# A change to a kernel

A Trainium2 kernel in Tile. Each change is traced through the code before it is run; then its result is given, and at the end why.

## The inputs

From the reference program:

~~~python
D_MODEL = 1024
BATCH = 1
SEQ = 256
DEPTH = 1
MIX_DIM = D_MODEL
HEAD_DIM = 64
ATTN_DIM = MIX_DIM // 2
N_ATTN_HEADS = ATTN_DIM // HEAD_DIM
POOL_DIM = MIX_DIM - ATTN_DIM
POOL_WINDOWS = (2, 4, 8, 16)
N_POOL_GROUPS = len(POOL_WINDOWS)
POOL_GROUP_DIM = POOL_DIM // N_POOL_GROUPS
Q_BLOCK = 128
IN_DIM = POOL_DIM + 3 * ATTN_DIM + N_ATTN_HEADS
N_EXPERT_GROUPS = 4
EXPERTS_PER_GROUP = 8
TOP_K = 2
D_EXPERT = D_MODEL // 2
PLE_DIM = 256
EPS = 1e-6
kernel_name = "hybrid_pool_fox_hmoe_ple"
_drawn_inputs = setup_inputs
def setup_inputs(seed: int = 0) -> dict:
    key = jax.random.key(seed)
    ks = jax.random.split(key, 24)
    L, D, H = DEPTH, D_MODEL, N_ATTN_HEADS
    G, E, F = N_EXPERT_GROUPS, EXPERTS_PER_GROUP, D_EXPERT
    nrm = lambda k, shape, fan_in: jax.random.normal(k, shape, jnp.float32) * (fan_in ** -0.5)
    gain = lambda k, shape: 1.0 + 0.02 * jax.random.normal(k, shape, jnp.float32)
    return {
        "x": jax.random.normal(ks[0], (BATCH, SEQ, D), jnp.float32),
        "p": jax.random.normal(ks[1], (L, BATCH, SEQ, PLE_DIM), jnp.float32),
        "g_mix": gain(ks[2], (L, D)),
        "w_in": nrm(ks[3], (L, D, IN_DIM), D),
        "b_f": jnp.linspace(1.0, 4.0, H, dtype=jnp.float32)[None, :] + 0.1 * jax.random.normal(ks[4], (L, H), jnp.float32),
        "w_pool": nrm(ks[5], (L, N_POOL_GROUPS, POOL_GROUP_DIM, POOL_GROUP_DIM), POOL_GROUP_DIM),
        "s_pool": gain(ks[6], (L, POOL_DIM)),
        "w_out": nrm(ks[7], (L, MIX_DIM, D), MIX_DIM),
        "g_ffn": gain(ks[8], (L, D)),
        "w_grp": nrm(ks[9], (L, D, G), D),
        "b_grp": 0.01 * jax.random.normal(ks[10], (L, G), jnp.float32),
        "w_rt": nrm(ks[11], (L, D, G * E), D),
        "b_rt": 0.01 * jax.random.normal(ks[12], (L, G * E), jnp.float32),
        "w_e_gate": nrm(ks[13], (L, G, E, D, F), D),
        "w_e_up": nrm(ks[14], (L, G, E, D, F), D),
        "w_e_down": nrm(ks[15], (L, G, E, F, D), F),
        "g_ple": gain(ks[16], (L, D)),
        "w_ple_gate": nrm(ks[17], (L, D, D), D),
        "w_ple_proj": nrm(ks[18], (L, PLE_DIM, D), PLE_DIM),
        "g_final": gain(ks[19], (D,)),
    }
def setup_inputs(seed=0):
    import zlib
    import numpy as np
    out = dict(_drawn_inputs(seed))
    spreads = {}
    factors = {'s_pool': 2.706,
     'b_grp': 8.0,
     'b_rt': 17.559,
     'g_ple': 64.0,
     'g_final': 8.009,
     'g_ffn': 3.869}
    for name, (base, spread) in spreads.items():
        noise = np.random.default_rng([zlib.crc32(name.encode()), seed]).standard_normal(out[name].shape)
        drawn = base * np.exp(spread * noise) if base else spread * noise
        out[name] = __import__('jax').numpy.asarray(drawn.astype(out[name].dtype))
    for name, factor in factors.items():
        out[name] = (out[name] * factor).astype(out[name].dtype)
    return out
~~~

## The kernel

This version passes the check below. Parts that the changes do not touch are left out, as marked.

~~~python
from contextlib import ExitStack
import concourse.bass as bass
import concourse.tile as tile
from concourse import mybir
from concourse.masks import make_identity
from concourse._compat import with_exitstack
F32 = mybir.dt.float32
F32R = mybir.dt.float32r
BF = mybir.dt.bfloat16
I32 = mybir.dt.int32
U32 = mybir.dt.uint32
AF = mybir.ActivationFunctionType
ALU = mybir.AluOpType
AX = mybir.AxisListType
PSUM = bass.MemoryType.PSUM
# ... lines 16 to 21 stand in the diff
    nc = tc.nc
    T, D = 256, 1024
    HD = 64
    NE, CAP, GCAP = 32, 32, 128
    NP, NQ = NE // 2, NE // 4
    const = ctx.enter_context(tc.tile_pool(name="const", bufs=1))
    big = ctx.enter_context(tc.tile_pool(name="big", bufs=1))
    wk = ctx.enter_context(tc.tile_pool(name="wk", bufs=1))
    st = ctx.enter_context(tc.tile_pool(name="st", bufs=1))
    psA = ctx.enter_context(tc.tile_pool(name="psA", bufs=2, space=PSUM))
    psB = ctx.enter_context(tc.tile_pool(name="psB", bufs=4, space=PSUM))
    def acc(name):
        return psA.tile([128, 512], F32, tag="acc", name=name)
    def tb_(name):
        return psA.tile([128, 512], F32, tag="t", name=name)
    def bankB(name):
        return psB.tile([128, 512], F32, tag="b", name=name)
    def region(i, name, dt=F32):
        return big.tile([128, 2048], dt, tag=f"R{i}", name=name)
    def halves(ids, name, rows):
        ts = [big.tile([128, 1024], F32, tag=f"R{i}", name=f"{name}{z}")
              .rearrange("p (k c) -> p k c", k=rows // 2) for z, i in enumerate(ids)]
        return ts, lambda r: ts[r // (rows // 2)][:, r % (rows // 2), :]
    def quarter(i, name, dt=F32):
        return big.tile([128, 1024], dt, tag=f"Q{i}", name=name)
    X = big.tile([128, 2, D], F32, tag="X", name="X")
    x_v = x[0].rearrange("(b p) d -> p b d", p=128)
    win_v = w_in[0].rearrange("(p k) c -> p k c", k=8)
    def by_cols(i, name, c0):
        ws = []
        for ch in range(2):
            w = region(i + ch, f"{name}{ch}").rearrange("p (k c) -> p k c", k=8)
# ... lines 54 to 61 left out
    nc.sync.dma_start(X[:, 0, :], x_v[:, 0, :])
    nc.sync.dma_start(X[:, 1, :], x_v[:, 1, :])
    for k2 in range(4):
        load_v(k2)
    wf = quarter(3, "wf")[:, 0:64].rearrange("p (k c) -> p k c", k=8)
    nc.sync.dma_start(wf, win_v[:, :, 2048:2056])
    sprow = quarter(1, "sprow")[0:4, 0:128]
    nc.sync.dma_start(sprow, s_pool[0].rearrange("(g p) -> g p", p=128))
    w_u = by_cols(10, "w_u", 0)
    rows = const.tile([1, 44], F32, name="rows")
    nc.sync.dma_start(rows[:, 0:8], b_f)
    nc.sync.dma_start(rows[:, 8:12], b_grp)
    nc.sync.dma_start(rows[:, 12:44], b_rt)
    w_q = by_cols(12, "w_q", 512)
    BD = region(7, "BD")
# ... lines 77 to 90 left out
    w_o = []
    for mh in range(4):
        w = region(16 + mh, f"w_o{mh}").rearrange("p (m d) -> p m d", m=2)
        nc.sync.dma_start(w, wo_v[:, 2 * mh:2 * mh + 2, :])
        w_o.append(w)
    ident = const.tile([128, 128], F32, name="ident")
# ... lines 97 to 103 stand in the diff
            nc.vector.tensor_scalar(v, sa, EPS, None, op0=ALU.add)
        else:
            nc.vector.tensor_scalar(v, sa, EPS, sb, op0=ALU.add, op1=ALU.add)
        yield
        nc.vector.tensor_scalar(z.bitcast(I32), v.bitcast(I32), -0.5, float(0x5F3759DF), op0=ALU.mult, op1=ALU.add)
        yield
        nc.vector.scalar_tensor_tensor(w, z, z, v, op0=ALU.mult, op1=ALU.mult)
        yield
        nc.vector.scalar_tensor_tensor(w, w, -10.0 / 3.0, w, op0=ALU.add, op1=ALU.mult)
        yield
        nc.vector.scalar_tensor_tensor(z, w, 5.0, z, op0=ALU.add, op1=ALU.mult)
# ... lines 115 to 123 stand in the diff
            steps = [g for g in steps if next(g, run) is not run]
    def rsqrt(*args):
        run(rsqrt_steps(*args))
    def sumsq(dst, src, name):
        junk = wk.tile([128, src.shape[1]], BF, tag="b", bufs=2, name=name)
        return nc.scalar.activation(junk, src, AF.Square, scale=D ** -0.5, accum_out=dst)
    def split(dst, src, parts=1):
        a = src.shape[1] if len(src.shape) == 3 else 1
        hi, lo = (dst[:, z * 1024:(z + 1) * 1024].rearrange("p (a b) -> p a b", a=a) for z in range(2))
        if a == 1:
            hi, lo = hi[:, 0, :], lo[:, 0, :]
        for i in range(parts):
            n = src.shape[1] // parts
            r = slice(i * n, (i + 1) * n)
            nc.scalar.copy(hi[:, r], src[:, r])
            nc.vector.tensor_tensor(lo[:, r], src[:, r], hi[:, r].bitcast(F32), op=ALU.subtract)
        return hi, lo
# ... lines 141 to 143 left out
    POOL_ORDER = (3, 2, 1, 0)
# ... lines 145 to 151 left out
    def split_upto(n):
        while nsplit[0] < min(n, len(pieces)):
            i = nsplit[0]
            nm, src = pieces[i]
            ready[nm] = split(region(2 + i % 3, "sp_" + nm, F32R), src, 2 if i == 0 else 1)
# ... lines 157 to 160 left out
    nc.gpsimd.affine_select(triu, ones, pattern=[[1, 128]], compare_op=ALU.is_ge, fill=0.0,
# ... lines 162 to 164 left out
    nc.gpsimd.affine_select(negm, negm, pattern=[[-1, 128]], compare_op=ALU.is_ge, fill=NEG,
# ... lines 166 to 168 left out
    for s in range(4):
        nc.vector.tensor_reduce(rsel[:, s:s + 1], id4[:, :, s, :], axis=AX.XY, op=ALU.add)
# ... lines 171 to 174 left out
    for i in range(2):
        for s in range(4):
            o = 4 * i + 8 * s
            nc.vector.tensor_reduce(hsel[:, i, s:s + 1], ident[:, o:o + 100:33], axis=AX.X, op=ALU.add)
# ... lines 179 to 197 left out
    for g, w in enumerate(WINDOWS):
        nc.gpsimd.tensor_scalar(ramp[:, g, :], ramp[:, g, :], float(w), None, op0=ALU.min)
    nc.vector.reciprocal(ramp, ramp)
    for g, w in enumerate(WINDOWS):
# ... lines 202 to 205 left out
    aTh = region(0, "aTh", F32R).rearrange("p (k t) -> p k t", k=8)
# ... lines 207 to 215 left out
    def x_split(ats, tb, kh, eng=nc.vector):
# ... lines 217 to 264 left out
    U = big.tile([128, 1024], F32, tag="R5b", name="U").rearrange("p (m t) -> p m t", m=4)
    for tb in range(2):
# ... lines 267 to 276 left out
    for tb in range(2):
# ... lines 278 to 284 left out
    def feature_block(nm, m):
        ps = bankB(f"ps_{nm}{m}")
# ... lines 287 to 291 left out
    def evacuate(ps, dst, m, scl=1.0):
# ... lines 293 to 295 left out
    def pool_group(g):
        u, src = U[:, g, :], U[:, g, :]
        for lv in range(g + 1):
            n = 1 << lv
            dst = BD[:, 512 + 256 * (lv % 2):768 + 256 * (lv % 2)]
            nc.gpsimd.tensor_copy(dst[:, 0:n], src[:, 0:n])
            nc.gpsimd.tensor_tensor(dst[:, n:T], src[:, n:T], src[:, 0:T - n], op=ALU.add)
            src = dst
        nc.gpsimd.tensor_tensor(src[:, 0:16], src[:, 0:16], ramp[:, g, :], op=ALU.mult)
        nc.gpsimd.tensor_scalar(src, src, 1.0 / WINDOWS[g], None, op0=ALU.mult)
        nc.gpsimd.tensor_tensor(u, src, u, op=ALU.subtract)
    def pool_map(g):
        ps = bankB(f"ps_y{g}")
# ... lines 309 to 312 left out
    ps = [feature_block("u", POOL_ORDER[i]) for i in range(2)]
# ... lines 314 to 316 left out
    for tb in range(2):
# ... lines 318 to 329 left out
    for tb in range(2):
# ... lines 331 to 334 left out
    for tb in range(2):
# ... lines 336 to 342 left out
    ps = feature_block("u", POOL_ORDER[2])
# ... lines 344 to 347 left out
    ps = feature_block("u", POOL_ORDER[3])
# ... lines 349 to 355 left out
    ps = feature_block("q", 0)
# ... lines 357 to 369 left out
        nc.vector.tensor_scalar(cpart, clo, lo, one, op0=ALU.mult, op1=ALU.add)
        nc.vector.scalar_tensor_tensor(c, chi, hi, cpart, op0=ALU.mult, op1=ALU.add)
# ... lines 372 to 374 left out
    for m in range(1, 4):
        ps = feature_block("q", m)
# ... lines 377 to 380 left out
    def scores(hp):
        S = [acc(f"S{2 * hp + s}") for s in range(2)]
        for c0, n, q0 in ((0, 128, 0), (128, 256, 128)):
            for s in range(2):
                hs = slice(64 * s, 64 * s + 64)
# ... lines 386 to 390 left out
            for s in range(2):
                r, i = (2 * hp + s) % 4, hp // 2
                rs = slice(32 * r, 32 * r + 32)
# ... lines 394 to 431 left out
        for c0, ps_, first, last in ((0, (0, 0), True, True), (128, (0, 1), True, False),
                                     (128, (1, 2), False, True)):
# ... lines 434 to 441 left out
    def out_proj(m, tbs=(0, 1), dhs=(0, 1)):
# ... lines 443 to 445 left out
        for tb in tbs:
            ts = slice(tb * 128, (tb + 1) * 128)
            l = (cTh[m // 4][:, m % 4, ts], cTl[m // 4][:, m % 4, ts])
            for dh in dhs:
                ds = slice(dh * 512, (dh + 1) * 512)
# ... lines 451 to 454 left out
    for m in range(4):
        ps = feature_block("k", m)
# ... lines 457 to 489 left out
    orr0 = wk.tile([128, 2, 128], F32, tag="c1", name="or0")
# ... lines 491 to 494 left out
    def add_mixed(tb, dh, eng=nc.vector):
        xs = X[:, tb, dh * 512:(dh + 1) * 512]
# ... lines 497 to 604 left out
    xgs, sws = {}, {}
    xgs[0] = quarter(0, "xg0").rearrange("p (k s) -> p k s", k=8)
    first_gain(range(4))
    for tb in range(2):
# ... lines 609 to 613 left out
    for tb in range(2):
# ... lines 615 to 637 left out
    def token_places():
        for tb in range(2):
# ... lines 640 to 645 left out
        for tb in range(2):
# ... lines 647 to 651 left out
        nc.vector.tensor_reduce(cmx[:, 0:1], pct[:, 0:32], axis=AX.X, op=ALU.max)
        nc.vector.tensor_reduce(cmx[:, 1:2], pct[:, 32:36], axis=AX.X, op=ALU.max)
# ... lines 654 to 658 left out
        nc.vector.tensor_scalar(ovi, most[0:1, :], float(CAP), None, op0=ALU.is_gt)
# ... lines 660 to 663 left out
        for tb in range(2):
# ... lines 665 to 669 left out
    queue = [("8a", "8b"), ("9a", "9b"), 10, 11, 12, 13, 14, 15, 0, 1, 7, 16, 17, 6, 18, 19, 2, 3, 4, ("5a", "5b")]
    def stream(name, src):
        i = queue.pop(0)
        rows = src.shape[1]
        if isinstance(i, tuple):
            ts, row = halves(i, name, rows)
            for z, t in enumerate(ts):
                nc.sync.dma_start(t, src[:, z * rows // 2:(z + 1) * rows // 2, :])
            return i, row
        w = region(i, name).rearrange("p (k c) -> p k c", k=rows)
        nc.sync.dma_start(w, src)
        return i, lambda r: w[:, r, :]
    def whole_region():
        return queue.pop(next(n for n, i in enumerate(queue) if not isinstance(i, tuple)))
    first = [None, None]
    def load_first(z):
        t = quarter(3 - z, f"w_first{z}").rearrange("p (k f) -> p k f", k=2)
        nc.sync.dma_start(t, wg_v[0, :, 2 * z:2 * z + 2, :])
        first[z] = t
    def load_last():
        gu, dn, used = {}, {}, []
        for j in range(2):
# ... lines 692 to 696 left out
            for h in range(2):
                part = wd_v[e, :, :, 512 * h:512 * h + 512] if j else wd_v[e, :, 2 * h:2 * h + 2, :]
                dn[j, h] = stream(f"wd{e}{h}", part)[1]
        queue.extend(used)
        return gu, dn
    def load_pair(pi):
# ... lines 703 to 706 left out
        for kh in range(2):
            for nm, v in (("g", wg_v), ("u", wu_v)):
                for j, e in enumerate(es):
# ... lines 710 to 717 left out
        for ch in range(2):
            for j, e in enumerate(es):
                i, dn[j, ch] = stream(f"wd{e}{ch}", wd_v[e, :, 2 * ch:2 * ch + 2, :])
                used.append(i)
        if pi == 0:
            used[0:2] = [("8a", "9a"), ("8b", "9b")]
        queue.extend(used)
        return gu, dn
# ... lines 726 to 732 stand in the diff
        for tb in range(2):
            nc.vector.tensor_scalar(pg_[:, tb, :], place1, place[:, tb, g:g + 1], None, op0=ALU.is_equal)
        return pg_
    def compact(g):
        pg_ = in_group(g)
        pa = tb_(f"aux{g}p")
        for tb in range(2):
            nc.tensor.matmul(pa[:, 0:19], lhsT=pg_[:, tb, :], rhs=aux[:, tb, g, :], start=tb == 0, stop=tb == 1)
        auxc[g] = st.tile([128, 19], F32, tag="auxc", bufs=2, name=f"auxc{g}")
        nc.vector.tensor_copy(auxc[g], pa[:, 0:19])
        Xc[g] = xrows[:, (g % 2) * 1024:(g % 2 + 1) * 1024]
        for dh in range(2):
            px = tb_(f"xc{g}{dh}")
            ds = slice(dh * 512, (dh + 1) * 512)
            for tb in range(2):
                nc.tensor.matmul(px, lhsT=pg_[:, tb, :], rhs=X[:, tb, ds], start=tb == 0, stop=tb == 1)
            nc.scalar.copy(Xc[g][:, ds], px)
    def row_numbers(g):
        rowi[g] = st.tile([128, 1], I32, name=f"rowi{g}")
        free = small(g)[:, 0:1]
        nc.vector.tensor_scalar(free, auxc[g][:, 1:2], -1.0, 1.0, op0=ALU.mult, op1=ALU.add)
        nc.vector.scalar_tensor_tensor(rowi[g], free, past, auxc[g][:, 0:1], op0=ALU.mult, op1=ALU.add)
    def one_hots(q):
        a, e = auxc[q // 2], 11 + 4 * (q % 2)
        oo = wk.tile([128, 2, 128], F32, tag="c1", name=f"oq{q}")
# ... lines 758 to 762 left out
    def gather(q, kh, orr):
        if q not in xgs:
            xgs[q] = quarter((0, 2)[q % 2], f"xg{q}").rearrange("p (k s) -> p k s", k=8)
        pg = tb_(f"pgx{q}{kh}")
        for k4 in range(4):
            nc.tensor.matmul(pg[:, k4 * 128:(k4 + 1) * 128], lhsT=Xc[q // 2][:, 4 * kh + k4::8], rhs=orr,
                             start=True, stop=True)
        nc.vector.tensor_tensor(xgs[q][:, 4 * kh:4 * kh + 4, :], pg.rearrange("p (k t) -> p k t", k=4),
                                gf[:, 4 * kh:4 * kh + 4, None].to_broadcast([128, 4, 128]), op=ALU.mult)
    def scatter_weights(q, oq):
        oc = wk.tile([128, 128], F32, tag="c2", name=f"oc{q}")
        e = 3 + 4 * (q % 2)
        nc.vector.tensor_tensor(oc.rearrange("p (e s) -> p e s", e=4), oq.rearrange("p (e s) -> p e s", e=4),
                                auxc[q // 2][:, e:e + 4, None].to_broadcast([128, 4, 32]), op=ALU.mult)
        pw = tb_(f"sw{q}p")
        nc.tensor.transpose(pw[:, 0:128], oc, ident)
        sws[q] = wk.tile([128, 128], F32, tag="k", bufs=3, name=f"sw{q}")
        nc.scalar.copy(sws[q], pw[:, 0:128])
    pair_w = load_pair(0)
    def gate_up(pi, kh, gu, pg):
        xg = xgs[pi // 2]
        for k in range(4 * kh, 4 * kh + 4):
            for c in range(4):
                j = c % 2
                sl = 64 * (pi % 2) + 32 * j
                nc.tensor.matmul(pg[32 * c:32 * c + 32, :], lhsT=xg[:, k, sl:sl + 32],
                                 rhs=gu["gu"[c // 2], j, kh](k % 4), start=k == 0, stop=k == 7,
                                 tile_position=(0, 32 * c))
    def hidden(pi, pg):
        act = wk.tile([128, 512], F32, tag="a", bufs=3, name=f"act{pi}")
# ... lines 793 to 795 left out
    def hidden_transposes(pi, act):
        pa = tb_(f"pa{pi}")
# ... lines 798 to 800 left out
        at = wk.tile([128, 4, 64], F32, tag="b", bufs=2, name=f"at{pi}")
        nc.vector.tensor_copy(at, pa[:, :256].rearrange("p (c s) -> p c s", c=4))
        return at
    def down(pi, act, dn, between=None):
# ... lines 805 to 807 left out
        pd = acc(f"pd{pi}")
        for c in range(4):
            for gI in range(4):
                j, dh = gI % 2, gI // 2
                nc.tensor.matmul(pd[32 * gI:32 * gI + 32, :], lhsT=at[:, c, 32 * j:32 * j + 32],
                                 rhs=dn[j, c // 2](c % 2)[:, dh * 512:(dh + 1) * 512],
                                 start=c == 0, stop=c == 3, tile_position=(0, 32 * gI))
        return pd
    def stack(pi, pd, ys):
        rs = slice(64 * (pi % 2), 64 * (pi % 2) + 64)
        nc.scalar.copy(ys[rs, 0:512], pd[0:64, :])
        nc.vector.tensor_copy(ys[rs, 512:1024], pd[64:128, :])
    Ys = {}
    def scatter(q, ys):
        g, last = q // 2, q == NQ - 2
        if q % 2 == 0:
            Ys[g] = [bankB(f"Y{g}{dh}") for dh in range(2)]
        for dh in range(2):
            nc.tensor.matmul(Ys[g][dh], lhsT=sws[q], rhs=ys[:, dh * 512:(dh + 1) * 512],
                             start=q % 2 == 0, stop=q % 2 == 1 or last)
    def load_embedding():
        p_in = wk.tile([128, 2, 256], F32, tag="b", bufs=2, name="p_in")
        nc.sync.dma_start(p_in, p[0, 0].rearrange("(b p) e -> p b e", p=128))
        i, wpp = stream("wpp", w_ple_proj[0].rearrange("(k p) c -> p k c", p=128))
        queue.append(i)
        return p_in, wpp
    def embedding(p_in, wpp):
        psp = tb_("ps_p")
# ... lines 836 to 839 left out
        pT = wk.tile([128, 2, T], F32, tag="a", bufs=3, name="pT")
        nc.vector.tensor_copy(pT, psp.rearrange("p (k t) -> p k t", k=2))
        for i in range(4):
            ps = tb_(f"pp{i}")
            for k in range(2):
                nc.tensor.matmul(ps, lhsT=pT[:, k, (i // 2) * 128:(i // 2 + 1) * 128],
                                 rhs=wpp(k)[:, (i % 2) * 512:(i % 2 + 1) * 512], start=k == 0, stop=k == 1)
            nc.scalar.copy(PP[:, i // 2, (i % 2) * 512:(i % 2 + 1) * 512], ps)
# ... lines 848 to 851 left out
    p0, p1 = queue[0:8], queue[8:20]
    queue[0:20] = p1[0:4] + p0[0:4] + p1[4:8] + p0[4:8] + p1[8:12]
    pgs0 = [acc(f"pg{pi}") for pi in range(2)]
# ... lines 855 to 858 left out
        for tb in range(2):
# ... lines 860 to 867 left out
    yss = {0: quarter(1, "ys0")}
    pd = down(0, act0, pws[0][1])
    act1 = hidden(1, pgs0[1])
    stack(0, pd, yss[0])
    pd = down(1, act1, pws[1][1])
    xrows = region(whole_region(), "xrows")
    compact(0)
    oq, orr = one_hots(0)
    scatter_weights(0, oq)
    oq, orr = one_hots(1)
    stack(1, pd, yss[0])
    for kh in range(2):
# ... lines 880 to 885 stand in the diff
        q, k = m // 2, m % 2
        return slice(256 * q + k, 256 * (q + 1), 2)
    def last_gain():
        nc.gpsimd.dma_start(gfB[0:1, :], g_final.rearrange("(o d) -> o d", o=1))
        pgs_ = [tb_(f"gfb{dh}") for dh in range(2)]
# ... lines 891 to 897 stand in the diff
            nc.vector.tensor_add(xs, xs, Ys[g][dh])
    def half_norm(g):
        half_squares(g)
        half_root(g)
    def half_squares(g, dhs=range(2)):
        for dh in dhs:
            sumsq(small(g)[:, 1 + dh:2 + dh], Xc[g][:, dh * 512:(dh + 1) * 512], f"sq3{g}{dh}")
# ... lines 905 to 911 stand in the diff
    def turn(g, mh):
        hT = fins[g][:, 0:1024].rearrange("p (m t) -> p m t", m=8)
        pt = tb_(f"ht{g}{mh}")
        for m4 in range(4):
            nc.tensor.transpose(pt[:, m4 * 128:(m4 + 1) * 128], Xc[g][:, chunk2(4 * mh + m4)], ident)
        nc.vector.tensor_tensor(hT[:, 4 * mh:4 * mh + 4, :], pt.rearrange("p (m t) -> p m t", m=4),
                                gpm[:, 4 * mh:4 * mh + 4, None].to_broadcast([128, 4, 128]), op=ALU.mult)
        hTs[g] = hT
    def z_direct(g, ms):
        n = 4 if g == LG else 2
        if g not in Z:
            Z[g] = [bankB(f"Z{g}{i}") for i in range(n)]
        c = 1024 // n
        for m in ms:
            for i in range(n):
                nc.tensor.matmul(Z[g][i][:, 0:c], lhsT=hTs[g][:, m, :], rhs=wpg[m // 2](m % 2)[:, c * i:c * i + c],
                                 start=m == 0, stop=m == 7 and g != LG)
    def embedding_rows(g, dh):
        if dh == 0:
            ings[g] = in_group(g)
            PPc[g] = fins[g][:, 1024:2048]
        ds = slice(dh * 512, (dh + 1) * 512)
        pp = tb_(f"ppc{g}{dh}")
# ... lines 935 to 954 stand in the diff
                                     bounds_check=T - 1, oob_is_err=False)
    def dense_path():
        tD = region(r_ht, "tD").rearrange("p (k t) -> p k t", k=8)
        for tb in range(2):
            for kh in range(2):
                pt = tb_(f"td{tb}{kh}")
                for k4 in range(4):
                    nc.tensor.transpose(pt[:, k4 * 128:(k4 + 1) * 128], X[:, tb, 4 * kh + k4::8], ident)
                nc.vector.tensor_copy(tD[:, 4 * kh:4 * kh + 4, tb * 128:(tb + 1) * 128],
                                      pt.rearrange("p (k t) -> p k t", k=4))
        dgd = wk.tile([128, 2, 128], F32, tag="c0", name="dgd")
        prd = tb_("prd")
        for tb in range(2):
            nc.vector.tensor_scalar(dgd[:, tb, :], ident, r2[:, tb:tb + 1], None, op0=ALU.mult)
            nc.tensor.matmul(prd[:, tb * 128:(tb + 1) * 128], lhsT=ones, rhs=dgd[:, tb, :], start=True, stop=True)
        rbd = wk.tile([128, T], F32, tag="c1", name="rbd")
# ... lines 971 to 975 left out
        with tc.For_i(0, NE, 1) as e:
            aD = [wk.tile([128, 2, T], F32, tag="b", bufs=2, name=f"aD{z}") for z in range(2)]
            for c in range(4):
                ph = [acc(f"ph{c}{j}") for j in range(2)]
                for j in range(2):
                    wgu = quarter(1 + j, f"wgu{c}{j}").rearrange("p (k f) -> p k f", k=8)
                    nc.gpsimd.dma_start(wgu, wgu_v[j][bass.ds(e, 1), :, :, c * 128:(c + 1) * 128]
# ... lines 983 to 990 left out
            nc.vector.tensor_copy(cc, comb[:, :, bass.ds(e, 1)].rearrange("p b o -> p (b o)"))
            for dh in range(2):
                pdd = [tb_(f"pdd{dh}{tb}") for tb in range(2)]
                for c in range(4):
                    wdc = wk.tile([128, 512], F32, tag="a", bufs=3, name=f"wdc{dh}{c}")
                    nc.gpsimd.dma_start(wdc, wd_v[bass.ds(e, 1), :, c, dh * 512:(dh + 1) * 512]
# ... lines 997 to 1000 left out
                for tb in range(2):
                    xs = X[:, tb, dh * 512:(dh + 1) * 512]
                    nc.vector.scalar_tensor_tensor(xs, pdd[tb], cc[:, tb:tb + 1], xs, op0=ALU.mult, op1=ALU.add)
        hD = region(r_ht, "hD").rearrange("p (m t) -> p m t", m=8)
        for tb in range(2):
            for mh in range(2):
                pt = tb_(f"hd{tb}{mh}")
                for m4 in range(4):
                    nc.tensor.transpose(pt[:, m4 * 128:(m4 + 1) * 128], X[:, tb, chunk2(4 * mh + m4)], ident)
                nc.vector.tensor_tensor(hD[:, 4 * mh:4 * mh + 4, tb * 128:(tb + 1) * 128],
                                        pt.rearrange("p (m t) -> p m t", m=4),
                                        gpm[:, 4 * mh:4 * mh + 4, None].to_broadcast([128, 4, 128]), op=ALU.mult)
        sD = st.tile([128, 2, 4], F32, name="sD")
        for tb in range(2):
# ... lines 1015 to 1021 stand in the diff
                zD = acc(f"zd{tb}{dh}")
                for m in range(8):
                    nc.tensor.matmul(zD, lhsT=hD[:, m, tb * 128:(tb + 1) * 128], rhs=wpg[m // 2](m % 2)[:, ds],
                                     start=m == 0, stop=m == 7)
                sg = wk.tile([128, 512], F32, tag="a", bufs=3, name=f"sgd{tb}{dh}")
                nc.scalar.activation(sg, zD, AF.Tanh, scale=rD[:, 0:1])
# ... lines 1028 to 1034 stand in the diff
                                               op1=ALU.mult)
        nc.gpsimd.dma_start(out[0].rearrange("(b p) d -> p b d", p=128), X)
    def new_quad(q):
        oqs[q] = one_hots(q)
    oqs = {}
    yTs, zls, ysl, zsl = {}, {}, {}, {}
    def half_of(pi):
        return slice(64 * (pi % 2), 64 * (pi % 2) + 64)
    def gained(pi):
        yTs[pi] = wk.tile([128, 8, 64], F32, tag="a", bufs=3, name=f"yT{pi}")
        pt = tb_(f"yt{pi}")
        rs = half_of(pi)
        for m in range(8):
            nc.tensor.transpose(pt[:, m * 64:(m + 1) * 64], yss[pi // 2][rs, chunk2(m)], ident[rs, rs])
        nc.vector.tensor_tensor(yTs[pi], pt.rearrange("p (m s) -> p m s", m=8),
                                gpm[:, :, None].to_broadcast([128, 8, 64]), op=ALU.mult)
    def z_rows(pi, ms=range(8)):
        if ms[0] == 0:
            zls[pi] = acc(f"zl{pi}")
        for m in ms:
            for dh in range(2):
                nc.tensor.matmul(zls[pi][64 * dh:64 * dh + 64, :], lhsT=yTs[pi][:, m, :],
                                 rhs=wpg[m // 2](m % 2)[:, dh * 512:(dh + 1) * 512],
# ... lines 1058 to 1082 stand in the diff
        scatter(q, yss[q])
    todo = {pi: [[], [], [], []] for pi in range(2, NP - 1)}
    def plan(pi, *places):
        for have, new in zip(todo[pi], places):
            have.extend(new)
# ... lines 1088 to 1122 stand in the diff
            f()
    for pi in range(2, NP - 1):
        gu, dn = pair_w
        if pi == 2:
            PP = region(whole_region(), "PP").rearrange("p (b d) -> p b d", b=2)
            emb = load_embedding()
        if pi == 4:
            wpg = load_gate()
# ... lines 1131 to 1137 stand in the diff
            in_order.enter_context(tc.manual_schedule(engines=ordered))
# ... lines 1139 to 1146 stand in the diff
        act = hidden(pi, pg)
        fill(pi, 1)
        pd = down(pi, act, dn, lambda: fill(pi, 2))
        stack(pi, pd, yss[pi // 2])
        fill(pi, 3)
    pi, Q = NP - 1, NQ - 1
    gu, dn = pair_w
# ... lines 1154 to 1162 stand in the diff
        if kh == 0:
            pgs[j] = acc(f"pg{pi}{j}")
        for k in range(4 * kh, 4 * kh + 4):
            for c in range(4):
                nc.tensor.matmul(pgs[j][32 * c:32 * c + 32, 0:256], lhsT=xgs[Q][:, k, rows_of(j)],
                                 rhs=gu["gu"[c // 2], j, kh](k % 4)[:, 256 * (c % 2):256 * (c % 2) + 256],
                                 start=k == 0, stop=k == 7, tile_position=(0, 32 * c))
    def hidden1(j):
        a = acts[j] = wk.tile([128, 256], F32, tag="a", bufs=3, name=f"act{pi}{j}")
        nc.scalar.activation(a[64:128, :], pgs[j][0:64, 0:256], AF.Silu)
        nc.vector.tensor_mul(a[64:128, :], a[64:128, :], pgs[j][64:128, 0:256])
    def hidden_transposes1(j):
        pa = tb_(f"pa{pi}{j}")
        for c in range(2):
            nc.tensor.transpose(pa[:, c * 64:(c + 1) * 64], acts[j][64:128, c * 128:(c + 1) * 128],
                                ident[64:128, 64:128])
# ... lines 1179 to 1206 stand in the diff
                             start=False, stop=False)
    def gained1(j, dh):
        if pi not in yTs:
            yTs[pi] = wk.tile([128, 8, 64], F32, tag="a", bufs=3, name=f"yT{pi}")
        pt = tb_(f"yt{pi}{j}{dh}")
        nc.tensor.transpose(pt[:, 0:128], wide[:, j, dh, :], ident)
        nc.vector.tensor_tensor(yTs[pi][:, 4 * dh:4 * dh + 4, 32 * j:32 * j + 32],
                                pt[:, 0:128].rearrange("p (m s) -> p m s", m=4),
                                gpm[:, 4 * dh:4 * dh + 4, None].to_broadcast([128, 4, 32]), op=ALU.mult)
    def z_rows1(j, ms):
        if ms[0] == 0:
            zl1[j] = acc(f"zl{pi}{j}")
        for m in ms:
            for g in range(4):
                nc.tensor.matmul(zl1[j][32 * g:32 * g + 32, 0:256], lhsT=yTs[pi][:, m, 32 * j:32 * j + 32],
                                 rhs=wpg[m // 2](m % 2)[:, 256 * g:256 * g + 256],
                                 start=m == 0, stop=m == 7, tile_position=(0, 32 * g))
    gate_up1(0, 0)
    z_direct(LG, (6, 7))
    gate_up1(0, 1)
    hidden1(0)
    z_rows(pi - 1, range(2))
    hidden_transposes1(0)
# ... lines 1230 to 1248 stand in the diff
    hidden1(1)
    z_scatter(range(2))
    hidden_transposes1(1)
# ... lines 1252 to 1277 stand in the diff
_OUTS = [((1, 256, 1024), 'float32')]
def kernel(**inputs):
    import numpy as _np
    import concourse.bacc as _bacc
    import concourse.tile as _tile
# ... lines 1283 to 1286 left out
    for name in _INS:
        a = _np.ascontiguousarray(inputs[name])
        arrays[f"in_{name}_dram"] = a
        args.append(nc.dram_tensor(f"in_{name}_dram", a.shape, _mybir.dt.from_np(a.dtype), kind="ExternalInput").ap())
    for i, (shape, dtype) in enumerate(_OUTS):
        dt = _mybir.dt.from_np(_np.dtype(dtype))
        args.append(nc.dram_tensor(f"out_{i}_dram", shape, dt, kind="ExternalOutput").ap())
# ... lines 1294 to 1297 left out
~~~

## The check

Each version is built for the chip and then run in the instruction-level simulator with its race detector on. The run must end, and the outputs must be finite and agree with the reference within bounds. A version can fail by a data race, a semaphore race, a deadlock, NaN or inf, wrong values, a read of memory that it has not written, or a refusal by the build. The simulator fills memory that was never written with NaN and refuses most reads of bytes that still belong to an earlier tile. Tile gives a tile its slot at its first write; tiles of one tag take their slots in the order in which the code first writes them, while other ready work may be reordered; a deadlock over slots is found when the kernel is built.

## Change 1, to the kernel above

~~~diff
--- before.py
+++ after.py
@@ -16,6 +16,7 @@
 NEG = -1.0e30
 EPS = 1e-6
 WINDOWS = (2, 4, 8, 16)
+RAW = -27.0 / 1024.0
 @with_exitstack
 def layer_kernel(ctx, tc, x, p, g_mix, w_in, b_f, w_pool, s_pool, w_out, g_ffn, w_grp, b_grp,
                  w_rt, b_rt, w_e_gate, w_e_up, w_e_down, g_ple, w_ple_gate, w_ple_proj, g_final, out):
@@ -97,7 +98,7 @@
     make_identity(nc, ident)
     ones = const.tile([128, 128], F32, name="ones")
     nc.gpsimd.memset(ones, 1.0)
-    def rsqrt_steps(dst, sa, sb, name, times=1.0):
+    def rsqrt_steps(dst, sa, sb, name, raw=False):
         t = st.tile([128, 3], F32, tag="rs", bufs=3, name=name)
         v, w, z = (t[:, i:i + 1] for i in range(3))
         if sb is None:
@@ -115,9 +116,10 @@
         yield
         nc.vector.scalar_tensor_tensor(w, z, z, v, op0=ALU.mult, op1=ALU.mult)
         yield
-        nc.vector.scalar_tensor_tensor(z, w, -64.0 / 3.0, z, op0=ALU.add, op1=ALU.mult)
-        yield
-        nc.vector.tensor_scalar(dst, z, -27.0 / 1024.0 * times, None, op0=ALU.mult)
+        nc.vector.scalar_tensor_tensor(dst if raw else z, w, -64.0 / 3.0, z, op0=ALU.add, op1=ALU.mult)
+        if not raw:
+            yield
+            nc.vector.tensor_scalar(dst, z, RAW, None, op0=ALU.mult)
     def run(*steps):
         steps = list(steps)
         while steps:
@@ -726,7 +728,7 @@
     Xc, auxc, rowi, smalls = {}, {}, {}, {}
     def small(g):
         if g not in smalls:
-            smalls[g] = st.tile([128, 8], F32, name=f"small{g}")
+            smalls[g] = st.tile([128, 9], F32, name=f"small{g}")
         return smalls[g]
     def in_group(g):
         pg_ = wk.tile([128, 2, 128], F32, tag="c0", name=f"ing{g}")
@@ -880,6 +882,7 @@
         gather(1, kh, orr)
     scatter_weights(1, oq)
     gpm = gp.rearrange("p q k -> p (q k)")
+    nc.gpsimd.tensor_scalar(gpm, gpm, 0.5 * RAW, None, op0=ALU.mult)
     hTs, PPc, Z, r3, ings = {}, {}, {}, {}, {}
     LG = 3
     def chunk2(m):
@@ -891,7 +894,7 @@
         for dh in range(2):
             nc.tensor.matmul(pgs_[dh], lhsT=ones[0:1, :], rhs=gfB[0:1, dh * 512:(dh + 1) * 512], start=True, stop=True)
         for dh in range(2):
-            nc.scalar.copy(gfB[:, dh * 512:(dh + 1) * 512], pgs_[dh])
+            nc.scalar.activation(gfB[:, dh * 512:(dh + 1) * 512], pgs_[dh], AF.Copy, scale=RAW)
     def add_rows(g):
         for dh in range(2):
             xs = Xc[g][:, dh * 512:(dh + 1) * 512]
@@ -905,7 +908,7 @@
     def half_root(g):
         s = small(g)[:, 1:3]
         r3[g] = small(g)[:, 3:4]
-        rsqrt(r3[g], s[:, 0:1], s[:, 1:2], f"r3s{g}", 0.5)
+        rsqrt(r3[g], s[:, 0:1], s[:, 1:2], f"r3s{g}", True)
     def fin_tile(g):
         return (big.tile([128, 2048], F32, tag="X", name=f"fin{g}") if g == LG else region(r_ht, f"fin{g}"))
     fins = {}
@@ -935,20 +938,24 @@
         for tb in range(2):
             nc.tensor.matmul(pp, lhsT=ings[g][:, tb, :], rhs=PP[:, tb, ds], start=tb == 0, stop=tb == 1)
         nc.scalar.activation(PPc[g][:, ds], pp, AF.Copy, scale=0.5)
-    def finish(g, sg, o):
-        n = len(Z[g])
-        c = 1024 // n
+    def gates(g):
+        c = 1024 // len(Z[g])
+        for i, z in enumerate(Z[g]):
+            nc.scalar.activation(fins[g][:, c * i:c * i + c], z[:, 0:c], AF.Tanh, scale=r3[g])
+    def finish(g, o):
+        sg, n = fins[g][:, 0:1024], len(Z[g])
+        us = [slice(1024 // n * i, 1024 // n * (i + 1)) for i in range(n)]
         hs = [slice(dh * 512, (dh + 1) * 512) for dh in range(2)]
-        s4, r4 = small(g)[:, 4:6], small(g)[:, 6:7]
-        for i in range(n):
-            nc.scalar.activation(sg[:, c * i:c * i + c], Z[g][i][:, 0:c], AF.Tanh, scale=r3[g])
-        for dh in range(2):
-            nc.vector.scalar_tensor_tensor(sg[:, hs[dh]], sg[:, hs[dh]], 1.0, PPc[g][:, hs[dh]], op0=ALU.add,
-                                           op1=ALU.mult)
-            nc.vector.tensor_add(Xc[g][:, hs[dh]], Xc[g][:, hs[dh]], sg[:, hs[dh]])
-            sumsq(s4[:, dh:dh + 1], Xc[g][:, hs[dh]], f"sq4{g}{dh}")
+        s4, r4 = small(g)[:, 4:8], small(g)[:, 8:9]
+        for i, u in enumerate(us):
+            nc.vector.scalar_tensor_tensor(sg[:, u], sg[:, u], 1.0, PPc[g][:, u], op0=ALU.add, op1=ALU.mult)
+            nc.vector.tensor_add(Xc[g][:, u], Xc[g][:, u], sg[:, u])
+            sumsq(s4[:, i:i + 1], Xc[g][:, u], f"sq4{g}{i}")
         nc.vector.tensor_tensor(o[:, hs[0]], Xc[g][:, hs[0]], gfB[:, hs[0]], op=ALU.mult)
-        rsqrt(r4, s4[:, 0:1], s4[:, 1:2], f"r4s{g}")
+        if n == 4:
+            nc.vector.tensor_add(s4[:, 0:1], s4[:, 0:1], s4[:, 1:2])
+            nc.vector.tensor_add(s4[:, 0:1], s4[:, 0:1], s4[:, 2:3])
+        rsqrt(r4, s4[:, 0:1], s4[:, n - 1:n], f"r4s{g}", True)
         nc.scalar.activation(o[:, hs[0]], o[:, hs[0]], AF.Copy, scale=r4)
         nc.vector.scalar_tensor_tensor(o[:, hs[1]], Xc[g][:, hs[1]], r4, gfB[:, hs[1]], op0=ALU.mult, op1=ALU.mult)
         nc.gpsimd.indirect_dma_start(out[0], bass.IndirectOffsetOnAxis(ap=rowi[g].bitcast(U32), axis=0), o, None,
@@ -1015,7 +1022,7 @@
             for dh in range(2):
                 sumsq(sD[:, tb, dh:dh + 1], X[:, tb, dh * 512:(dh + 1) * 512], f"sqd{tb}{dh}")
             rD = st.tile([128, 2], F32, name=f"rD{tb}")
-            rsqrt(rD[:, 0:1], sD[:, tb, 0:1], sD[:, tb, 1:2], f"rd3{tb}", 0.5)
+            rsqrt(rD[:, 0:1], sD[:, tb, 0:1], sD[:, tb, 1:2], f"rd3{tb}", True)
             for dh in range(2):
                 ds = slice(dh * 512, (dh + 1) * 512)
                 xs = X[:, tb, ds]
@@ -1028,7 +1035,7 @@
                 nc.vector.scalar_tensor_tensor(sg, sg, 1.0, PP[:, tb, ds], op0=ALU.add, op1=ALU.mult)
                 nc.vector.scalar_tensor_tensor(xs, sg, 0.5, xs, op0=ALU.mult, op1=ALU.add)
                 sumsq(sD[:, tb, 2 + dh:3 + dh], xs, f"sqe{tb}{dh}")
-            rsqrt(rD[:, 1:2], sD[:, tb, 2:3], sD[:, tb, 3:4], f"rd4{tb}")
+            rsqrt(rD[:, 1:2], sD[:, tb, 2:3], sD[:, tb, 3:4], f"rd4{tb}", True)
             for dh in range(2):
                 ds = slice(dh * 512, (dh + 1) * 512)
                 nc.vector.scalar_tensor_tensor(X[:, tb, ds], X[:, tb, ds], rD[:, 1:2], gfB[:, ds], op0=ALU.mult,
@@ -1058,25 +1065,24 @@
                                  start=m == 0, stop=m == 7, tile_position=(0, 64 * dh))
         if ms[-1] == 7:
             stack(pi, zls[pi], zs)
-    swq = sw1 = w = zs = last_o = None
+    sw1 = zs = last_o = oq1 = None
     def last_slots():
-        nonlocal swq, sw1, w, zs, last_o
-        last = region(r_ht, "last")
-        zs, last_o = last[:, 0:1024], last[:, 1024:2048]
-        w = st.tile([128, 2], F32, name="w")
-        nc.vector.tensor_reduce(w[:, 0:1], sws[NQ - 1], axis=AX.X, op=ALU.add)
-        swq = wk.tile([128, 128], F32R, tag="k", bufs=3, name="swq")
-        nc.vector.tensor_scalar(swq, sws[NQ - 1], 0.0, None, op0=ALU.is_gt)
+        nonlocal oq1
         oq1 = wk.tile([128, 128], F32, tag="c0", name="oq1")
-        ps = tb_("sw1p")
         nc.vector.tensor_tensor(oq1.rearrange("p (g s) -> p g s", g=4),
                                 auxc[LG][:, 18:19, None].to_broadcast([128, 4, 32]),
                                 slot1[:, None, :].to_broadcast([128, 4, 32]), op=ALU.is_equal)
+        nc.vector.tensor_scalar(oq1, oq1, auxc[LG][:, 10:11], None, op0=ALU.mult)
+    def last_weights():
+        nonlocal sw1
+        ps = tb_("sw1p")
         nc.tensor.transpose(ps[:, 0:128], oq1, ident)
-        nc.tensor.matmul(ps[:, 128:129], lhsT=oq1, rhs=auxc[LG][:, 10:11], start=True, stop=True)
-        sw1 = wk.tile([128, 128], F32R, tag="c1", name="sw1")
+        sw1 = wk.tile([128, 128], F32, tag="c1", name="sw1")
         nc.scalar.copy(sw1, ps[:, 0:128])
-        nc.scalar.copy(w[:, 1:2], ps[:, 128:129])
+    def last_rows_home():
+        nonlocal zs, last_o
+        last = region(r_ht, "last")
+        zs, last_o = last[:, 0:1024], last[:, 1024:2048]
     def new_fin(g):
         fins[g] = fin_tile(g)
     def scatter_q(q):
@@ -1088,35 +1094,37 @@
     def zs_of(g, *ms):
         return [lambda m=m: z_direct(g, (m,)) for m in ms]
     def quad_rows(q):
-        return ([lambda: new_quad(q), lambda: gather(q, 0, oqs[q][1])], [lambda: gather(q, 1, oqs[q][1])],
-                [lambda: scatter_weights(q, oqs[q][0])])
+        return ([lambda: gather(q, 0, oqs[q][1])], [lambda: gather(q, 1, oqs[q][1]),
+                                                    lambda: scatter_weights(q, oqs[q][0])])
     def group_body(g):
-        plan(4 * g + 2, [lambda: scatter_q(2 * g), lambda: row_numbers(g)])
         if g < LG:
-            plan(4 * g + 3, [lambda: compact(g + 1)], *quad_rows(2 * g + 2))
+            plan(4 * g + 2, [lambda: scatter_q(2 * g), lambda: row_numbers(g)])
+            plan(4 * g + 3, [lambda: compact(g + 1), lambda: new_quad(2 * g + 2)], *quad_rows(2 * g + 2))
     def group_ends(g):
         p, e = 4 * g, g - 1
         rows = quad_rows(2 * g + 1)
-        plan(p, [lambda: scatter_q(2 * g - 1)], rows[0], rows[1] + [lambda: add_rows(e)],
-             rows[2] + [lambda: new_fin(e), lambda: turn(e, 0), lambda: turn(e, 1), lambda: half_norm(e)])
+        plan(p, [lambda: scatter_q(2 * g - 1), lambda: new_quad(2 * g + 1), lambda: add_rows(e)], rows[0], rows[1],
+             [lambda: e < LG - 1 and new_fin(e), lambda: turn(e, 0), lambda: turn(e, 1), lambda: half_norm(e)])
         emb2 = [lambda dh=dh: embedding_rows(e, dh) for dh in range(2)]
-        end = [lambda: finish(e, fins[e][:, 0:1024], fins[e][:, 1024:2048])]
-        if g == LG:
-            plan(p, [], [], [], zs_of(e, 0, 1))
-            plan(p + 1, zs_of(e, 2, 3, 4), zs_of(e, 5), zs_of(e, 6), zs_of(e, 7) + emb2 + end)
-        else:
+        end = [lambda: gates(e), lambda: finish(e, fins[e][:, 1024:2048])]
+        if g < LG:
             plan(p + 1, zs_of(e, 0, 1, 2), zs_of(e, 3), zs_of(e, 4), zs_of(e, 5, 6, 7))
             plan(p + 2, [], emb2[:1], emb2[1:], end)
+        else:
+            plan(p, [], [], [], zs_of(e, 0, 1, 2))
+            plan(p + 1, zs_of(e, 3, 4), zs_of(e, 5), zs_of(e, 6), zs_of(e, 7) + end[:1])
+            plan(p + 2, [], [], end[1:])
     for g in range(4):
         group_body(g)
         if g:
             group_ends(g)
     plan(2, [], [], [], [lambda: embedding(*emb)])
     plan(4, [], [], [], [last_gain])
-    plan(11, [], [], [], [lambda: new_fin(LG), lambda: embedding_rows(LG, 0), lambda: embedding_rows(LG, 1),
-                          lambda: row_numbers(LG)])
-    plan(14, [lambda: add_rows(LG), last_slots, lambda: turn(LG, 0), lambda: turn(LG, 1)] + zs_of(LG, 0),
-         zs_of(LG, 1, 2), zs_of(LG, 3), zs_of(LG, 4, 5) + [lambda: gained(14)])
+    plan(11, [], [], [], [lambda g=g, dh=dh: (dh or new_fin(g), embedding_rows(g, dh))
+                          for g in (LG - 1, LG) for dh in range(2)] + [lambda: row_numbers(LG)])
+    plan(13, [], [], [], [last_slots, lambda: scatter_q(NQ - 2), lambda: add_rows(LG), last_weights])
+    plan(14, [lambda: turn(LG, 0), lambda: turn(LG, 1)] + zs_of(LG, 0, 1),
+         zs_of(LG, 2), zs_of(LG, 3), zs_of(LG, 4, 5) + [last_rows_home, lambda: gained(14)])
     rv = nc.values_load(ovi[0:1, 0:1], min_val=0, max_val=1)
     def fill(pi, n):
         for f in todo[pi][n]:
@@ -1131,7 +1139,7 @@
             r_ht = whole_region()
             gfB = quarter(3, "gfB")
         if pi == 8:
-            fill(pi, 0)
+            todo[pi][0].pop(0)()
             in_order.close()
             with tc.If(rv > 0):
                 dense_path()
@@ -1139,8 +1147,7 @@
         pair_w = load_pair(pi + 1)
         pg = acc(f"pg{pi}")
         gate_up(pi, 0, gu, pg)
-        if pi != 8:
-            fill(pi, 0)
+        fill(pi, 0)
         if pi % 2 == 0:
             yss[pi // 2] = quarter(1, f"ys{pi // 2}")
         gate_up(pi, 1, gu, pg)
@@ -1154,9 +1161,7 @@
     ys, Zl = yss[Q], Z[LG]
     pgs, acts, ats1, zl1 = {}, {}, {}, {}
     wide = last_o[:, 0:512].rearrange("p (j d c) -> p j d c", j=2, d=2)
-    zhl = quarter(0, "zhl", F32R)
-    yhl = region(queue.pop(0), "yhl", F32R).rearrange("p (n m c) -> p n m c", n=2, m=8)
-    zh, zlo = zhl[:, 0:256], zhl[:, 256:512]
+    zw = quarter(0, "zw")[:, 0:256]
     def rows_of(j):
         return slice(half_of(pi).start + 32 * j, half_of(pi).start + 32 * j + 32)
     def gate_up1(j, kh):
@@ -1179,28 +1184,25 @@
         ats1[j] = wk.tile([128, 2, 64], F32, tag="b", bufs=2, name=f"at{pi}{j}")
         nc.vector.tensor_copy(ats1[j], pa[:, 0:128].rearrange("p (c s) -> p c s", c=2))
     def down1(j, dh, rhs):
-        pd = acc(f"pd{pi}{j}{dh}")
+        pd = (tb_ if dh else acc)(f"pd{pi}{j}{dh}")
         for c in range(4):
             for g in range(4):
                 nc.tensor.matmul(pd[32 * g:32 * g + 32, 0:128],
                                  lhsT=ats1[j][:, c % 2, 32 * (c // 2):32 * (c // 2) + 32],
                                  rhs=rhs(c)[:, chunk2(g)], start=c == 0, stop=c == 3, tile_position=(0, 32 * g))
-        nc.scalar.activation(wide[:, j, dh, :], pd[:, 0:128], AF.Copy, scale=w[:, 1:2] if j else 1.0)
-    def pair_of(d, src):
-        hi, lo = d
-        nc.scalar.copy(hi, src)
-        nc.vector.tensor_tensor(lo, src, hi.bitcast(F32), op=ALU.subtract)
-    def last_rows(dh):
+        nc.scalar.copy(wide[:, j, dh, :], pd[:, 0:128])
+    def last_rows(j, dh):
         for g in range(4):
-            pair_of([yhl[rows_of(1), n, 4 * dh + g, :] for n in range(2)], wide[32 * g:32 * g + 32, 1, dh, :])
+            o, i = ys[rows_of(j), chunk2(4 * dh + g)], wide[32 * g:32 * g + 32, j, dh, :]
+            if j and g % 2:
+                nc.scalar.copy(o, i)
+            else:
+                (nc.vector if j else nc.gpsimd).tensor_copy(o, i)
     def y_last(dh):
+        ds = slice(dh * 512, (dh + 1) * 512)
         pys = tb_(f"yl{dh}")
-        for n in range(2):
-            nc.tensor.matmul(pys, lhsT=swq, rhs=yhl[:, n, 4 * dh:4 * dh + 4, :], start=n == 0, stop=n == 1)
-        return pys
-    def add_last(dh, pys):
-        xs = Xc[LG][:, dh * 512:(dh + 1) * 512].rearrange("p (q c k) -> p q k c", q=2, k=2)
-        nc.vector.tensor_add(xs, xs, pys.rearrange("p (q k c) -> p q k c", q=2, k=2))
+        nc.tensor.matmul(pys, lhsT=sws[Q], rhs=ys[:, ds], start=True, stop=True)
+        nc.vector.tensor_add(Xc[LG][:, ds], Xc[LG][:, ds], pys)
     def z_scatter(gs):
         for g in gs:
             nc.tensor.matmul(Zl[g][:, 0:256], lhsT=sws[Q][0:96, :], rhs=zs[0:96, 256 * g:256 * g + 256],
@@ -1230,19 +1232,14 @@
     z_rows(pi - 1, range(2, 3))
     for dh in range(2):
         down1(0, dh, lambda c: dn[0, c // 2](c % 2)[:, 512 * dh:512 * dh + 512])
-    z_rows(pi - 1, range(3, 8))
+    z_rows(pi - 1, range(3, 5))
     for dh in range(2):
         gained1(0, dh)
-        for g in range(4):
-            nc.gpsimd.tensor_copy(ys[rows_of(0), chunk2(4 * dh + g)], wide[32 * g:32 * g + 32, 0, dh, :])
+        last_rows(0, dh)
+    z_rows(pi - 1, range(5, 8))
     z_rows1(0, range(4))
     gate_up1(1, 0)
     z_rows1(0, range(4, 8))
-    for m in range(0, 8, 2):
-        src = ys[0:96, 128 * m:128 * m + 256].rearrange("p (c k) -> p k c", k=2)
-        hi, lo = (yhl[0:96, n, m:m + 2, :] for n in range(2))
-        nc.scalar.activation(hi, src, AF.Copy, scale=w[0:96, 0:1])
-        nc.vector.scalar_tensor_tensor(lo, src, w[0:96, 0:1], hi.bitcast(F32), op0=ALU.mult, op1=ALU.subtract)
     for g in range(4):
         nc.scalar.copy(zs[rows_of(0), 256 * g:256 * g + 256], zl1[0][32 * g:32 * g + 32, 0:256])
     gate_up1(1, 1)
@@ -1252,26 +1249,25 @@
     down1(1, 0, dn[1, 0])
     z_scatter(range(2, 4))
     gained1(1, 0)
-    last_rows(0)
+    last_rows(1, 0)
     down1(1, 1, dn[1, 1])
     z_rows1(1, (0, 1))
     gained1(1, 1)
-    ys0 = y_last(0)
-    last_rows(1)
-    add_last(0, ys0)
+    last_rows(1, 1)
+    y_last(0)
+    half_squares(LG, (0,))
     z_rows1(1, (2, 3))
-    ys1 = y_last(1)
+    y_last(1)
+    half_squares(LG, (1,))
     z_rows1(1, range(4, 8))
-    add_last(1, ys1)
-    half_squares(LG)
-    pair_of((zh, zlo), zl1[1][:, 0:256])
     half_root(LG)
+    nc.scalar.copy(zw, zl1[1][:, 0:256])
     for g in range(4):
         rs = slice(32 * g, 32 * g + 32)
-        for n, part in enumerate((zh, zlo)):
-            nc.tensor.matmul(Zl[g][:, 0:256], lhsT=sw1[rs, :], rhs=part[rs, :], start=False, stop=n == 1,
-                             tile_position=(32 * g, 0))
-    finish(LG, fins[LG][:, 0:1024], last_o)
+        nc.tensor.matmul(Zl[g][:, 0:256], lhsT=sw1[rs, :], rhs=zw[rs, :], start=False, stop=True,
+                         tile_position=(32 * g, 0))
+    gates(LG)
+    finish(LG, last_o)
     in_order.close()
 _INS = ['x', 'p', 'g_mix', 'w_in', 'b_f', 'w_pool', 's_pool', 'w_out', 'g_ffn', 'w_grp', 'b_grp',
         'w_rt', 'b_rt', 'w_e_gate', 'w_e_up', 'w_e_down', 'g_ple', 'w_ple_gate', 'w_ple_proj', 'g_final']
~~~

### Trace

1. Diff in order.
 - `RAW` constant; `rsqrt_steps(..., raw)` writes `dst` without the final multiply.
 - `small` grows from 8 to 9 columns.
 - `gpm` scaled in place on GpSimd by `0.5 * RAW`; `gfB` evacuated with `scale=RAW`.
 - `half_root`, both `rD` roots and `r4` use raw.
 - `finish` split into `gates` (reads Z banks, writes `fins[g][:, 0:1024]`) and `finish(g, o)`.
 - `last_slots` split three ways: `oq1` (tag c0), `sw1` (tag c1, now F32), `last` (`r_ht`); `swq` and `w` removed.
 - Plans moved; for pi 8 only one entry runs before the If.
 - Tail: `yhl`, `zhl` removed, `zw` on Q0; `down1` uses tag t for dh 1; `last_rows(j, dh)`; `y_last` adds directly; `half_squares` split.

2. Does the raw root keep its scale and sign? The old result was `z*(w - 64/3) * RAW * times`. Raw omits `RAW * times`. For r3 the factor 0.5*RAW now sits in `gpm`, which multiplies every `hT`, `yTs` and `hD`, so all terms of Z and `zD` carry it before the Tanh. For r4 the RAW sits in `gfB`, used by both halves of `o` and by the dense output. Both negative signs cancel. The raw generator ends after its last instruction, and `next(g, run)` then returns `run`, so it is dropped from the list. Values agree.

3. `gfB[0:1]` is the DMA'd row and also the copy's destination. Both `pgs_` matmuls precede the first activation in program order, and the Tile dependencies on `gfB` order them. `gpm` is scaled once, before the first `turn` at pi 4 and before the dense path at pi 8. Who writes `gp` stands in left-out lines; the printed code rearranges it just above the scaling.

4. Columns of `small`: free 0, squares 1:3, r3 3, s4 4:8, r4 8. With n=4, u = 0:256 to 768:1024 fill s4[0..3]; s4[0] takes s4[1] and s4[2], and the root adds s4[3:4]. With n=2 it adds s4[0] and s4[1]. All are written before being read.

5. `finish` for g=2: sg is `fins[2][:, 0:1024]`, and PPc and `o` share 1024:2048. Every PPc read comes in the unit loop before `o[:, hs[0]]` is written. `gates(2)` overwrites hT after `zs_of(2, 7)`, in pi 13 place 3. For LG, hT is last read by `z_direct(LG, (6, 7))`, well before `gates(LG)`.

6. PSUM tag b, 4 banks. Pi 10: Ys[2] takes 2 while Z[1] holds 2 until place 3. Pi 12 place 0: `scatter_q(5)` then `add_rows(2)` frees Ys[2]; Z[2] takes 2 at place 3. Pi 13 place 3: `gates(2)` reads Z[2]; then `scatter_q(6)` takes two and `add_rows(LG)` drains them. The order holds because `group_ends(3)` planned its entries before `plan(13, ...)`. Pi 14 place 0: `z_direct(LG)` takes four, with all four earlier holders already read. No wait cycle.

7. Does `scatter_q(6)` in pi 13 read a complete `yss[6]`? Quad 6 is pi 12 and 13, and `stack(13, ...)` precedes `fill(13, 3)`. Yss[7] takes Q1 only in pi 14. Tag k holds sws[5], [6], [7], with [5] finished at pi 12 place 0. Closed.

8. Region `r_ht`: fins[1] ends at pi 10 place 3; fins[2] first written at pi 11 place 3 by `embedding_rows(2, 0)`; the lambda `dh or new_fin(g)` calls `new_fin` at dh 0 only, and `e < LG - 1 and` skips a second creation for e=2. `finish(2)` runs at pi 14 place 2, `last_rows_home` at place 3. The first write into `last` waits for the scatter DMA's release. `new_fin(LG)` takes tag X after `compact(3)`, the last reader of X, at pi 11 place 0.

9. Could `finish(2)` inside `down(14)` stall on tag b? Its two junk tiles may sit beside a live `at14` in two slots. The junks have no later reader, so a slot frees as each activation ends; and if one had to wait for `at14`, the down matmuls on TensorE depend on neither junk. No cycle follows.

10. Tags c0 and c1: ings[2], then ings[3] in pi 11, then `oq1` in pi 13; `in_group` is not called after. `sw1` follows the quad 7 one-hots, last read at pi 12 place 2. At pi 8, `pop(0)` removes `scatter_q(3)`, the first entry; `new_quad(5)` and `add_rows(1)` run after the If, so dense's c1 tile `rbd` does not displace a live one-hot.

11. Last expert's weight: `oq1` is the slot comparison times `auxc[:, 10:11]`; transposed, sw1 row 32g+s carries the token weight. `wide` is now unweighted, so z1 is weighted once. `y_last` uses `sws[Q]`, whose weights come from columns 7:11, against unweighted `ys`. Also once.

12. `ys` rows: 0:64 from `stack(14)`, 64:96 from `last_rows(0, dh)`, 96:128 from `last_rows(1, dh)`. For dh=0, chunks 0..3 cover columns 0:512; for dh=1, 4..7 cover 512:1024. Both j calls precede the matching `y_last`. Each 32-row copy has 128 elements on both sides; GpSimd touches SBUF only.

13. Tag acc in the tail: pg0 in A, zl14 in B, pd(0,0) in A after `hidden1(0)`, zl1[0] in A, pg1 in B after `stack(14)`; then pd(1,0) in A and zl1[1] in B. Tag t tiles are each evacuated before the second next. Junks of the split `half_squares` follow `down1(0)` and `down1(1, 1)`, which end the `ats1` tiles. `zw` takes Q0 after xgs[6], read last in pi 13.

14. Final Z matmuls: row tile 32g goes to bank Zl[g], one distinct bank each. The Trainium skill (PSUM) makes different row tiles in one bank at once the collision; concurrent ones here differ in bank. They use `start=False`, so they add onto written columns 0:256. All operands are F32.

15. The riskiest access is the four-bank `Z[LG]` allocation at pi 14, closed by `gates(2)` and `add_rows(LG)` placed in pi 13. Next is the folded scale, closed by every Z contribution passing through `gpm`. No fault was found in the printed lines, so the forecast is a pass, with residual doubt about left-out lines on `gp` and slots.

Verdict before the run: it passes the check (chance of passing: 83 in 100).

### Result

The version passed the check. It also gave the right result on a Trainium2 chip.

## Why change 1 passed

A near version deadlocked:

~~~text
DeadlockException: Deadlock detected!
Tile rbd_2473 (needed by I-2441, BassTileConditionalBlock from kernel.py::1144) is waiting for a slot of tag 'c1' of pool 'wk' (bufs=1); all of that tag's slots are held by oq5_2435.
Tile wg1900_2774 (needed by I-2776, InstDMACopy from kernel.py::679) is waiting for a slot of tag 'R8b' of pool 'big' (bufs=1); all of that tag's slots are held by wg1600_2305.
Tile wg1901_2775 (needed by I-2777, InstDMACopy from kernel.py::679) is waiting for a slot of tag 'R9b' of pool 'big' (bufs=1); all of that tag's slots are held by wg1601_2306.
[cut]
~~~

From that version to this one:

~~~diff
--- before.py
+++ after.py
@@ -1140,5 +1140,5 @@
             gfB = quarter(3, "gfB")
         if pi == 8:
-            fill(pi, 0)
+            todo[pi][0].pop(0)()
             in_order.close()
             with tc.If(rv > 0):
@@ -1148,6 +1148,5 @@
         pg = acc(f"pg{pi}")
         gate_up(pi, 0, gu, pg)
-        if pi != 8:
-            fill(pi, 0)
+        fill(pi, 0)
         if pi % 2 == 0:
             yss[pi // 2] = quarter(1, f"ys{pi // 2}")
~~~

The tightest place is tag `c1` of pool `wk`, which has one slot. `new_quad(5)` now stands in place 0 of pi 8. Its `one_hots` writes `oq5` under that tag, and `gather(5, ...)` and `scatter_weights(5, ...)` read it in places 1 and 2, after the conditional block. `dense_path()` needs `c1` itself for `rbd`.

The near version ran `fill(pi, 0)` before `tc.If(rv > 0)`, which traced all of `scatter_q(3)`, `new_quad(5)` and `add_rows(1)`. The message follows: `rbd_2473`, needed by the conditional block, waits for `c1`, held by `oq5_2435`. The readers that would free it are traced behind the block. The waits of `wg1900` and `wg1901` on `wg1600` and `wg1601` are likely consequences, since pair 8's matmuls also come after the block.

`todo[pi][0].pop(0)()` runs only `scatter_q(3)`. The unconditional `fill(pi, 0)` after `gate_up(pi, 0, gu, pg)` runs the other two. At the block `oq4` has had its last reads in pi 7, so `rbd` gets the slot and `oq5` takes it afterwards.

The rule, a held slot of a one-slot tag blocking a tile needed before the holder's last reader, comes from the code and the message.

The trace in hindsight. The forecast was right. Step 10 decided it: it named `scatter_q(3)` as the popped entry, put `new_quad(5)` after the If, and named `rbd` and tag c1. The near version's message names the same pair of tiles. Step 15 ranked the four-bank `Z[LG]` allocation and the folded scale as riskiest and did not mention this slot.

Step 3 leaned on the left-out lines that write `gp`; step 9 leaned on the left-out start of `down`. The pass settles both doubts, in the simulator and, for the output, on the chip run.

To carry over. When a planned step that creates a tile of a one-slot tag moves to an earlier place, check whether a conditional block that writes the same tag now falls between that tile's creation and its last reader.
